# A change to a kernel

A Trainium2 kernel in Tile. Each change is traced through the code before it is run; then its result is given, and at the end why.

## The inputs

From the reference program:

~~~python
D_MODEL = 1024
BATCH = 1
SEQ = 256
DEPTH = 2
GRID_W = 64
CTX_LEN = 256
HEAD_DIM = 64
A_HEADS = 4
A_VDIM = 2 * HEAD_DIM
A_WIDTH = A_HEADS * A_VDIM
B_HEADS = 8
B_KV_HEADS = 2
B_REP = B_HEADS // B_KV_HEADS
B_WIDTH = B_HEADS * HEAD_DIM
A_Q_COLS = A_HEADS * 2 * HEAD_DIM
A_K_COLS = A_HEADS * 2 * HEAD_DIM
A_V_COLS = A_WIDTH
B_Q_COLS = B_HEADS * HEAD_DIM
B_K_COLS = B_KV_HEADS * HEAD_DIM
B_V_COLS = B_KV_HEADS * HEAD_DIM
IN_COLS = A_Q_COLS + A_K_COLS + A_V_COLS + B_Q_COLS + B_K_COLS + B_V_COLS
IN_SPLITS = (A_Q_COLS,
             A_Q_COLS + A_K_COLS,
             A_Q_COLS + A_K_COLS + A_V_COLS,
             A_Q_COLS + A_K_COLS + A_V_COLS + B_Q_COLS,
             A_Q_COLS + A_K_COLS + A_V_COLS + B_Q_COLS + B_K_COLS)
MIX_WIDTH = A_WIDTH + B_WIDTH
CONV_WIDTH = 3
MLP_HIDDEN = 4 * D_MODEL
ROPE_THETA = 10000.0
ROPE_FREQS = HEAD_DIM // 4
Q_BLOCK = 128
N_EVEN = (DEPTH + 1) // 2
N_ODD = DEPTH // 2
N_MOD = 6
EPS = 1e-6
DEPTH_2 = 1
def setup_inputs(seed=0):
    out = dict(first_inputs(seed))
    for name, value in second_inputs(seed + 1).items():
        if name != "x":
            out[name + "_2"] = value
    return out
def setup_inputs(seed=0):
    import zlib
    import numpy as np
    out = dict(_drawn_inputs(seed))
    spreads = {}
    factors = {'diff_lambda': 8.0,
     'diff_subln_g': 8.0,
     'q_norm_g': 8.0,
     'k_norm_g': 8.0,
     'conv_b': 8.0,
     'moba_q_gain_2': 5.832,
     'moba_k_gain_2': 4.59,
     'ffn_norm_g_2': 8.0,
     'peer_w_q_2': 3.982,
     'peer_sub_keys_2': 3.956,
     'peer_u_2': 4.364,
     'peer_v_2': 3.966}
    for name, (base, spread) in spreads.items():
        noise = np.random.default_rng([zlib.crc32(name.encode()), seed]).standard_normal(out[name].shape)
        drawn = base * np.exp(spread * noise) if base else spread * noise
        out[name] = __import__('jax').numpy.asarray(drawn.astype(out[name].dtype))
    for name, factor in factors.items():
        out[name] = (out[name] * factor).astype(out[name].dtype)
    return out
~~~

## The kernel

This version passes the check below. Parts that the changes do not touch are left out, as marked.

~~~python
import math
from contextlib import ExitStack, contextmanager, nullcontext
import numpy as np
import concourse.bass as bass
import concourse.tile as tile
from concourse import mybir
F32 = mybir.dt.float32
F32R = mybir.dt.float32r
BF16 = mybir.dt.bfloat16
I32 = mybir.dt.int32
U32 = mybir.dt.uint32
AF = mybir.ActivationFunctionType
OP = mybir.AluOpType
AX = mybir.AxisListType
PSUM = bass.MemoryType.PSUM
DRAM = bass.MemoryType.DRAM
D = 1024
KD = 8
S = 256
NT = 2
HID = 4096
ALPHA = float(4 ** 0.25)
EPS = 1e-6
NEG = -1e30
GRID_W = 64
LAM_INIT = 0.8 - 0.6 * math.exp(0.0)
RECT = ((0, 1, 16), (1, 2, 8), (2, 4, 5), (4, 8, 3), (8, 16, 1))
NCAND = sum((b - a) * w for a, b, w in RECT)
TL = 384
RES = 2
ALAG = 2
LEAD = 2
EARLY = 32
SPARE = 1.6
RATE = 5
HOT, LAG = 10, 8
PE = mybir.EngineType.PE
ORDERED = (mybir.EngineType.Activation, mybir.EngineType.DVE, mybir.EngineType.Pool, PE)
# ... lines 39 to 75 left out
class Net:
    def __init__(self, tc, ins, out, dbg):
        self.tc, self.nc, self.i, self.out, self.dbg = tc, tc.nc, ins, out, dbg
        self.bg = []
        self.n, self.pace, self.credit = 0, 1.2, 0.0
        self.normed = None
        self.mod, self.gate, self.loose = {}, {}, set()
    def name(self, p):
        self.n += 1
        return f"{p}{self.n}"
    def dump(self, key, ap):
        if self.dbg and key in self.dbg:
            self.nc.sync.dma_start(self.dbg[key], ap)
    def tick(self):
        self.credit += self.pace
        while self.credit >= 1.0:
            self.credit -= 1.0
            if self.bg and next(self.bg[0], 0) is None:
                self.bg.pop(0)
    def finish(self, g):
        for _ in g:
            pass
        if g in self.bg:
            self.bg.remove(g)
    def mm3(self, ps, a, b, ak, bk, start, stop):
        nc = self.nc
        nc.tensor.matmul(ps, ak(a[0]), bk(b[0]), start=start, stop=False, skip_group_check=True)
        nc.tensor.matmul(ps, ak(a[0]), bk(b[1]), start=False, stop=False, skip_group_check=True)
        self.last = nc.tensor.matmul(ps, ak(a[1]), bk(b[0]), start=False, stop=stop, skip_group_check=True)
    def slab(self, src, k0, c0, w=512, pool=None, early=False):
        nc = self.nc
        if not early:
            self.tick()
        raw = self.raw.tile([128, 2, 512], F32, name="raw")
        nc.sync.dma_start(raw[:, :, :w], src[k0 * 128:(k0 + 2) * 128, c0:c0 + w].rearrange("(k p) n -> p k n", p=128))
        pool = pool or self.wsp
        hi = pool.tile([128, 2, 512], F32R, name="whi")
        lo = pool.tile([128, 2, 512], F32R, name="wlo")
        after = None if early else self.normed
        with self.tc.issue_after(after.ins) if after else nullcontext():
            self.high = nc.scalar.activation(hi[:, :, :w], raw[:, :, :w], AF.Copy)
        self.low = nc.vector.tensor_tensor(lo[:, :, :w], raw[:, :, :w], hi[:, :, :w].bitcast(F32), op=OP.subtract)
        return hi, lo
    def split(self, full, hi, lo):
        self.rounded = self.nc.scalar.activation(hi, full, AF.Copy)
        return self.nc.vector.tensor_tensor(lo, full, hi.bitcast(F32), op=OP.subtract)
    def acc(self):
        return self.ps.tile([128, 512], F32, name="acc", bufs=4)
    def wk(self):
        return self.ps.tile([128, 512], F32, name="wk", bufs=4)
    def rsqrt(self, x, n):
        nc = self.nc
        p = self.sm
        t = p.tile([128, 16], I32, name="rs_i")
        y = p.tile([128, 16], F32, name="rs_y", bufs=8)
        z = p.tile([128, 16], F32, name="rs_z")
        nc.vector.tensor_scalar(t[:, :n], x.bitcast(I32), 1, None, op0=OP.arith_shift_right)
        nc.vector.tensor_scalar(y[:, :n].bitcast(I32), t[:, :n], -1.0, float(0x5f3759df), op0=OP.mult, op1=OP.add)
        for _ in range(3):
# ... lines 135 to 138 left out
    def rsqrt_of_sum(self, ss):
        nc = self.nc
        v = self.sm.tile([128, 1], F32, name="rv_v")
        nc.vector.tensor_scalar(v, ss, -4.0 / D, -4.0 * EPS, op0=OP.mult, op1=OP.add)
        y = self.sm.tile([128, 1], F32, name="rv_y")
        z = self.sm.tile([128, 1], F32, name="rv_z")
        q = self.sm.tile([128, 1], F32, name="rv_q")
# ... lines 146 to 148 left out
        o = self.sm.tile([128, 1], F32, name="rv_o", bufs=6)
        nc.vector.scalar_tensor_tensor(o, z, 3.0, y, op0=OP.add, op1=OP.mult)
        return o
    def rms(self, src):
        nc = self.nc
        j = self.wd.tile([128, D], BF16, name="junk", bufs=1)
        ss = self.sm.tile([128, 1], F32, name="rms_s")
        nc.scalar.activation(j, src, AF.Square, accum_out=ss)
        return self.rsqrt_of_sum(ss)
    def transpose_in(self, src, t, hT, A=None, B=None, kd=KD):
        nc = self.nc
        sl = slice(t * 128, (t + 1) * 128)
        for g in range(kd // 4):
            ks = slice(g * 4, g * 4 + 4)
            pair = isinstance(hT, tuple)
            full = self.wd.tile([128, 4, 128], F32, name="full", bufs=3) if pair else hT[:, ks, sl]
            p = self.wk()
            for k in range(4):
                nc.tensor.transpose(p[:, k * 128:(k + 1) * 128], src[:, (g * 4 + k) * 128:(g * 4 + k + 1) * 128],
                                    self.ident)
            if A is None:
# ... lines 170 to 185 left out
    def hT(self):
        return tuple(self.hp.tile([128, KD, S], F32R, name="hT", bufs=4) for _ in range(2))
    def x8(self, shape, dt=F32):
        return self.xp.tile(shape, dt, name="x8", bufs=3)
    def bcast(self, src, off, n=D, name="gb", pool=None, bufs=2):
        g = (pool or self.wd).tile([128, n], F32, name=name, bufs=bufs)
        self.nc.gpsimd.dma_start(g, bass.AP(tensor=src.tensor, offset=src.offset + off, ap=[[0, 128], [1, n]]))
        return g
    def lin_T(self, src, c0, n, acts, k=KD, skew=(), last=None, early=()):
        for c in range(0, n, 512):
            w = min(512, n - c)
            slabs = {}
            for p0 in range(0, len(acts), 2):
# ... lines 199 to 206 left out
                for k0, x in order:
# ... lines 208 to 213 left out
                    if k0 + 2 == k:
                        yield (h, t), c // 512, ps[x]
    def lin_by_tile(self, src, h, pool, n=None):
        slabs = {}
        for t in range(NT):
            for c in range(2):
                ps = self.acc()
                for k0 in range(0, KD, 2):
                    if t == 0:
                        slabs[c, k0] = self.slab(src, k0, c * 512, pool=pool if (c if n is None else len(slabs) < n) else None)
                    for kk in (k0, k0 + 1):
                        self.mm3(ps, h, slabs[c, k0], lambda a: a[:, kk, t * 128:(t + 1) * 128],
                                 lambda b: b[:, kk - k0, :], kk == 0, kk == KD - 1)
                yield t, c, ps
    def lin_F(self, hT, src, c0, first=False):
        if first:
            for (h, t), c, ps in self.lin_T(src, c0, 512, [(hT, 0), (hT, 1)], skew=(0,), early=(0,)):
                o = self.wd.tile([128, 512], F32, name="mr", bufs=2)
# ... lines 232 to 238 left out
        for k0 in range(0, KD, 2):
# ... lines 240 to 248 left out
    def ada_sums(self, l, g):
        nc = self.nc
        w, ab = self.i["ada_w"][l], self.i["ada_b"]
        self.mod[l, g] = t = self.cp.tile([128, 2, 8], F32, name=f"m{l}{g}")
        raw, stage, acc = {}, [], None
        def product(f, acc):
# ... lines 255 to 263 left out
            b = self.adp.tile([128, 512], F32, name="adab", bufs=1)[:, :256]
# ... lines 265 to 269 left out
            def gate():
                nc.vector.tensor_tensor(b, p[:, :256], b, op=OP.add)
                self.gate[l, g] = gt = self.dr.tile([D], F32, name=f"gate{l}{g}")
                for j in range(4):
                    nc.gpsimd.dma_start(gt[j * 256:(j + 1) * 256], b[32 * j:32 * j + 1, :])
            return gate
        for n in range(2 * KD + 3):
# ... lines 277 to 284 left out
            if n < 2 * KD:
                f, k = divmod(n, KD)
                raw[n] = self.adp.tile([128, 1024], F32, name="adaw", bufs=3)
# ... lines 288 to 302 left out
    def ada_products(self, l, g):
# ... lines 304 to 306 left out
        b = self.adp.tile([128, 512], F32, name="adab", bufs=1)
# ... lines 308 to 313 left out
        raw = {}
        for n in range(2 * KD + 1):
            if n < 2 * KD:
                k, f = divmod(n, 2)
                raw[n] = self.adp.tile([128, 1024], F32, name="adaw", bufs=3)
# ... lines 319 to 321 left out
            if n > 0:
                k, f = divmod(n - 1, 2)
                with self.tc.issue_after(self.last.ins):
                    for j in range(4):
                        x = nc.tensor.matmul(ps[32 * j:32 * j + 32, f * 256:(f + 1) * 256], self.cT[:, k, :],
                                             raw[n - 1][:, j * 256:(j + 1) * 256], start=(n == 1), stop=(k == KD - 1),
                                             tile_position=(0, 32 * j), skip_group_check=True)
                        self.loose.add(x.ins.name)
            if n < 2 * KD:
# ... lines 331 to 333 left out
        if g:
            gt = self.dr.tile([D], F32, name=f"gate{l}{g}")
# ... lines 336 to 340 left out
    def ada_fm(self, rows, name):
        nc = self.nc
        p = self.wk()
        for c in range(4):
            nc.tensor.transpose(p[:, c * 128:(c + 1) * 128], rows[:, c * 128:(c + 1) * 128], self.ident)
        t = self.cp.tile([128, 2, 8], F32, name=name)
        pv = p.rearrange("p (c j m) -> p m j c", c=4, j=4)
        nc.vector.tensor_copy(t.rearrange("p f (j c) -> p (f j) c", j=2), pv[:, 0, :, :])
        return t
    def add_norm(self, t, ps, gate):
        nc = self.nc
        r = self.wd.tile([128, D], F32, name="resid", bufs=RES)
        sm = self.sm.tile([128, 2], F32, name="ln_s")
# ... lines 354 to 358 left out
        nm = self.sm.tile([128, 1], F32, name="ln_m")
        nc.vector.scalar_tensor_tensor(nm, sm[:, 0:1], sm[:, 1:2], self.rD, op0=OP.add, op1=OP.mult)
        j = self.wd.tile([128, D], BF16, name="junk", bufs=1)
        ss = self.sm.tile([128, 1], F32, name="ln_q")
# ... lines 363 to 366 left out
    def affine_x(self, t, r, g, b):
        nc = self.nc
        nc.vector.tensor_tensor(self.X[:, t, :], r, g, op=OP.mult)
        nc.vector.tensor_tensor(self.X[:, t, :], self.X[:, t, :], b, op=OP.add)
    def affine_fm(self, gcol, bcol, sc, sh, name):
        nc = self.nc
        A = self.cp.tile([128, 8], F32, name=name + "A")
        B = self.cp.tile([128, 8], F32, name=name + "B")
        nc.vector.scalar_tensor_tensor(A, sc, 1.0, gcol, op0=OP.add, op1=OP.mult)
        nc.vector.scalar_tensor_tensor(B, sc, 1.0, bcol, op0=OP.add, op1=OP.mult)
        nc.vector.tensor_tensor(B, B, sh, op=OP.add)
        return A, B
    def mlp(self, l, hT, done, vectors):
        nc = self.nc
        w1, w2 = self.i["mlp_w1"][l], self.i["mlp_w2"][l]
        acc, hids = {}, {}
        def up(j):
            hid = self.x8([128, 2, 4, S], F32R)
            hids[j] = (hid[:, 0], hid[:, 1])
            for bs, ts, ps in self.lin_F(hT, w1, j * 512, first=(j == 0)):
                r = self.wd.tile([128, 512], F32, name="mr", bufs=2).rearrange("p (n t) -> p n t", n=ps.shape[1])
                nc.scalar.activation(r, ps, AF.Relu)
                nc.vector.tensor_tensor(r, r, r, op=OP.mult)
                self.split(r, hids[j][0][:, bs, ts], hids[j][1][:, bs, ts])
        def down(j, wx):
            if j == 0:
                acc.update({(c, t): self.acc() for t in range(NT) for c in range(2)})
            hid = hids.pop(j)
            slabs = {}
            if j < 7:
                order = [(k0, c, t) for k0 in (0, 2) for c in range(2) for t in range(NT)]
            else:
                order = [(k0, c, t) for t in range(NT) for c in range(2) for k0 in (0, 2)]
            for k0, c, t in order:
                if (k0, c) not in slabs:
                    slabs[k0, c] = self.slab(w2, j * 4 + k0, c * 512, pool=wx)
                s = slice(t * 128, (t + 1) * 128)
                for m in range(2):
                    kk = k0 + m
                    self.mm3(acc[c, t], hid, slabs[k0, c], lambda a: a[:, kk, s], lambda b: b[:, m, :],
                             j == 0 and kk == 0, j == 7 and kk == 3)
                if j == 7 and k0 == 2 and c == 1:
                    done(t, (acc[0, t], acc[1, t]))
        with self.tc.tile_pool(name=f"wx{l}", bufs=4, reuse_waits="tile") as wx:
            up(0)
            for j in range(8):
                if j < 7:
                    up(j + 1)
                if j == 1:
                    vectors()
                down(j, wx)
def staggered(n, first, second, lag):
    held = {}
    for k in range(n + lag):
        if k < n:
            held[k] = first(k)
        if k >= lag:
            second(k - lag, held.pop(k - lag))
def rope_apply(net, z, nh, cosT, sinT, dst, halfview, rstd=None):
    nc = net.nc
    n = nh * 64
    t1 = net.wa.tile([128, 512], F32, name="rp1", bufs=1)
    t2 = net.wa.tile([128, 512], F32, name="rp2", bufs=1)
# ... lines 430 to 448 left out
def head_rms(net, z, nh, scale=None):
    nc = net.nc
    n = nh * 64
    j = net.wa.tile([128, 512], F32, name="rp1", bufs=1)
    nc.scalar.activation(j[:, :n], z, AF.Square, scale=1.0 if scale is None else scale)
    ss = net.sm.tile([128, 8], F32, name="hss")
    nc.vector.tensor_reduce(ss[:, :nh], j[:, :n].rearrange("p (h d) -> p h d", h=nh), axis=AX.X, op=OP.add)
    nc.vector.tensor_scalar(ss[:, :nh], ss[:, :nh], 1.0 / 64, EPS, op0=OP.mult, op1=OP.add)
    r = net.rsqrt(ss[:, :nh], nh)
    if scale is not None:
        nc.vector.tensor_scalar(r, r, scale, None, op0=OP.mult)
    return r
def trans4(net, src, dst, n=4, vector=False):
    nc = net.nc
    p = net.wk()
    for k in range(n):
        nc.tensor.transpose(p[:, k * 128:(k + 1) * 128], src[:, k * 128:(k + 1) * 128], net.ident)
    p = p[:, :n * 128].rearrange("p (k t) -> p k t", k=n)
    if vector:
        nc.vector.tensor_copy(dst, p)
    else:
        nc.scalar.activation(dst, p, AF.Copy)
def softmax_rows(net, sc, e):
    nc = net.nc
    m = net.sm.tile([128, 1], F32, name="smx")
    nc.vector.tensor_reduce(m, sc, axis=AX.X, op=OP.max, negate=True)
    ss = net.sm.tile([128, 1], F32, name="sms")
    net.exp = nc.scalar.activation(e, sc, AF.Exp, bias=m, accum_out=ss)
    r = net.sm.tile([128, 1], F32, name="smr")
    nc.vector.reciprocal(r, ss)
    return r
def start(net, hL, hC):
    nc, tc, i = net.nc, net.tc, net.i
    w = i["attn_w_in"][0]
    m00 = net.cp.tile([128, 2, KD, 2], F32, name="m00")
    acts = [(hC, 0), (hC, 1), (hL, 0), (hL, 1)]
    ps = [net.acc() for _ in acts]
    with tc.tile_pool(name="start", bufs=1, reuse_waits="tile") as st:
        bias = st.tile([128, 2, KD], F32, name="bias")
        nc.gpsimd.dma_start(bias, i["k_b00"])
        sel = st.tile([128, 2], F32, name="sel")
        nc.gpsimd.dma_start(sel, i["k_sel"])
        zero = st.tile([128, 512], BF16, name="zero")
        nc.vector.memset(zero, 0.0)
        def keep_busy(n):
            p = net.wk()
            for _ in range(n):
                r = nc.tensor.matmul(p, zero[:, :128], zero, start=True, stop=True)
            return r
        f = {m: net.x8([128, KD, S]) for m in (1, 0)}
        sl, block, half, mod, idle = {}, {}, {}, {}, None
        def modulation(k):
# ... lines 501 to 503 left out
            a = st.tile([128, KD, 2, 128], F32, name="a00", bufs=3)
# ... lines 505 to 525 left out
            r = st.tile([128, 2, 128], F32, name="r00", bufs=2)
# ... lines 527 to 539 left out
        def products(k, js):
            for j in js:
                h, t = acts[j]
                s = slice(t * 128, (t + 1) * 128)
                with tc.issue_after((block[k + 1] if j < 2 else mod[k + 1]).ins) if k < KD - 1 else nullcontext():
                    net.mm3(ps[j], h, sl[k], lambda q: q[:, k, s], lambda b: b[:, k % 2, :], k == 0, k == KD - 1)
                if j == 1:
                    half[k] = net.last
# ... lines 548 to 553 left out
def first_attention(net, hL, hC, kps):
    nc, tc, i = net.nc, net.tc, net.i
    w = i["attn_w_in"][0]
    with tc.tile_pool(name="at", bufs=1, reuse_waits="tile") as ap:
        net.wa = ap
        qA = net.wd.tile([128, 4, S], F32, name="gb", bufs=2)
        kA = net.x8([128, 4, 512])
        qB = net.wd.tile([128, 4, S], F32, name="gb", bufs=2)
        kB = ap.tile([128, 2, 512], F32, name="kB")
        vA = net.x8([128, 4, 512])
        vB = ap.tile([128, 4, 128], F32, name="vB")
# ... lines 565 to 567 left out
        lv = ap.tile([128, 4, 64], F32, name="lv")
        nc.gpsimd.dma_start(lv, bass.AP(tensor=i["diff_lambda"].tensor, offset=i["diff_lambda"].offset,
                                        ap=[[0, 128], [64, 4], [1, 64]]))
        gt = ap.tile([128, NT, 6, 64], F32, name="gt")
# ... lines 572 to 584 left out
        def key_tile(h, t):
            return (2 if h is hL else 0) + t
        def qk_chunk(acts, dstq):
            for (h, t), ps in acts:
                o = net.wa.tile([128, 512], F32, name="qk_o", bufs=2)
                if h is hL:
                    rope_apply(net, ps, 8, *((net.tabs[:, t, 0, :], net.tabs[:, t, 1, :]) if dstq is kA else
                                        (gt[:, t, 4, :], gt[:, t, 5, :])), o, (2, 16))
                else:
                    nc.scalar.activation(o, ps, AF.Copy)
                kt = key_tile(h, t) if dstq is kA else t
                trans4(net, o, dstq[:, :, kt * 128:(kt + 1) * 128])
# ... lines 597 to 600 left out
        lj = ap.tile([128, 64], F32, name="lj")
        ls = ap.tile([128, 2], F32, name="ls")
# ... lines 603 to 608 left out
        nlam = ap.tile([128, 1], F32, name="nlam")
# ... lines 610 to 612 left out
        def a_weights(t, only=None):
            s = slice(t * 128, (t + 1) * 128)
            ps = {}
            def scores(h):
                e = net.wd.tile([128, 2, 512], F32, name="resid", bufs=RES)
# ... lines 618 to 624 left out
                nr = net.sm.tile([128, 1], F32, name="nr")
# ... lines 626 to 629 left out
            def turn(h, e):
                net.tick()
                ps[h] = ap.tile([128, 4, 128], F32, name="pT", bufs=4)
                trans4(net, e[:, 0, :], ps[h])
# ... lines 634 to 637 left out
        def a_out(t, ps):
# ... lines 639 to 644 left out
            j = ap.tile([128, 512], F32, name="rp1", bufs=1)
            nc.scalar.activation(j, o_ps, AF.Square)
            ss = net.sm.tile([128, 8], F32, name="hss")
# ... lines 648 to 650 left out
            o = ap.tile([128, 512], F32, name="qk_o", bufs=2)
# ... lines 652 to 656 left out
        def a_turn_out(t, o):
            s = slice(t * 128, (t + 1) * 128)
            f = ap.tile([128, 4, 128], F32, name="pT", bufs=4)
            trans4(net, o, f)
            net.split(f, yT[0][:, 0:4, s], yT[1][:, 0:4, s])
        for (h, t), c, ps in net.lin_T(w, 2048, 256, ctx + lat):
            kt = key_tile(h, t)
            rs = head_rms(net, ps[:, 0:128], 2)
            o = net.wa.tile([128, 128], F32, name="bk_o", bufs=2)
# ... lines 666 to 673 left out
            od = net.wa.tile([128, 2, 2, 64], F32, name="bk_d", bufs=2)
# ... lines 675 to 677 left out
        for (h, t), c, ps in net.lin_T(w, 1536, 512, lat):
            rs = head_rms(net, ps, 8)
            o = net.wa.tile([128, 512], F32, name="qk_o", bufs=2)
# ... lines 681 to 688 left out
        def b_scores(n):
            t, g = divmod(n, 4)
            net.tick()
            e = e_b[:, n % 2]
            sc = [net.wk(), net.acc()]
            for u in range(2):
                r = slice(64 * u, 64 * u + 64)
                nc.tensor.matmul(sc[u], qB[r, g, t * 128:(t + 1) * 128], kB[r, g // 2, :], start=True, stop=True)
            for u in range(2):
                rr = softmax_rows(net, sc[u], e[:, u, :])
                nc.vector.tensor_scalar(e[:, u, :], e[:, u, :], rr, None, op0=OP.mult)
            return e
        def b_turn(n, e):
            net.tick()
            for u in range(2):
                trans4(net, e[:, u, :], e[:, u, :].rearrange("p (k t) -> p k t", k=4), vector=(u == 1))
# ... lines 705 to 719 left out
        def out1(n, e):
            oa[1] = a_out(1, p1)
# ... lines 722 to 727 left out
        held = {}
# ... lines 729 to 737 left out
def conv_mix(net, hT, vec, yT):
# ... lines 739 to 742 left out
    with tc.tile_pool(name="cv", bufs=1, reuse_waits="tile") as cp:
        for half in range(2):
            gc = cp.tile([128, 4, S], F32, name="gc", bufs=2)
            up = cp.tile([128, 4, S + 2], F32, name="up", bufs=2)
            y = cp.tile([128, 4, S], F32, name="cy", bufs=2)
# ... lines 748 to 763 left out
def second_mixer(net, hT, rs, done, ahead):
# ... lines 765 to 767 left out
    with tc.tile_pool(name="m2", bufs=1, reuse_waits="tile") as mp:
        net.wa = mp
# ... lines 770 to 775 left out
        for a in range(2):
            for (h, t), c, ps in net.lin_T(w, 512 * a, 512, act, skew=(0,) if a == 0 else (), early=(0,) if a == 0 else ()):
                o = mp.tile([128, 512], F32, name="qk_o", bufs=2)
                dr = net.sm.tile([128, 8], F32, name="dr")
# ... lines 780 to 785 left out
        def r_scores(h):
# ... lines 787 to 794 left out
            p = mp.tile([128, 3, 128], F32, name="rp", bufs=3)
# ... lines 796 to 799 left out
        def r_out(h, p):
# ... lines 801 to 810 left out
            for t in range(NT):
                mv = net.sm.tile([128, 4, 2], F32, name="gn_m")
                for k in range(4):
                    st = net.sm.tile([128, 6], F32, name="gn_s")
                    nc.vector.bn_stats(st, o_ps[t][:, k * 128:(k + 1) * 128])
                    nc.vector.bn_aggr(mv[:, k, :], st)
                ve = net.sm.tile([128, 4], F32, name="gn_v")
# ... lines 818 to 825 left out
        mqk = mp.tile([128, 2, 4, S], F32, name="mqk")
        mv_ = mp.tile([128, NT, 512], F32, name="mvv")
        for a, g in ((0, gq), (1, gk)):
            for (h, t), c, ps in net.lin_T(w, 3072 + 512 * a, 512, act):
                hr = head_rms(net, ps, 8, rs[:, t:t + 1])
                o = mp.tile([128, 512], F32, name="qk_o", bufs=2)
# ... lines 832 to 838 left out
        aT = net.hp.tile([128, 2, 4, S], F32R, name="hT", bufs=4)
        aT = (aT[:, 0], aT[:, 1])
        o_m, b_m = [net.acc() for _ in range(NT)], {}
        def m_scores(k):
            g, t = divmod(k, NT)
            n = (t + 1) * 128
            if t == 0:
                b_m[0] = mp.tile([128, 2, 256], F32, name="bias", bufs=2)
# ... lines 847 to 855 left out
            e = mp.tile([128, 2, 256], F32, name="sme", bufs=3)[:, :, :n]
# ... lines 857 to 861 left out
        def m_turn(k, e):
            n = 2 * (k % NT + 1)
            pT = mp.tile([128, 4, 128], F32, name="pT", bufs=2)
            p = net.wk()
            for j in range(n):
                u, kt = divmod(j, n // 2)
                nc.tensor.transpose(p[:, j * 128:(j + 1) * 128], e[:, u, kt * 128:(kt + 1) * 128], net.ident)
            nc.scalar.activation(pT[:, :n, :], p[:, :n * 128].rearrange("p (k t) -> p k t", k=n), AF.Copy)
            return pT
        def m_out(k, pT):
            g, t = divmod(k, NT)
            for kt in range(t + 1):
                for u in range(2):
                    h = 2 * g + u
                    nc.tensor.matmul(o_m[t][64 * u:64 * u + 64, g * 128:(g + 1) * 128], mv_[:, kt, h * 64:h * 64 + 64],
                                     pT[:, u * (t + 1) + kt, :], start=(kt == 0), stop=(kt == t),
                                     tile_position=(0, 64 * u), skip_group_check=True)
        rg = net.lin_T(w, 2048, 1024, act)
        def gated(n):
            for _, ((h, t), c, ps) in zip(range(n or 4), rg):
                s = slice(c * 512, (c + 1) * 512)
                g = mp.tile([128, 512], F32, name="qk_o", bufs=2)
                nc.scalar.activation(g, ps, AF.Silu, scale=rs[:, t:t + 1])
                nc.vector.tensor_tensor(ro[:, t, s], ro[:, t, s], g, op=OP.mult)
        held = {}
# ... lines 887 to 896 left out
        for t in range(NT):
            f = mp.tile([128, 4, 128], F32, name="pT", bufs=2)
# ... lines 899 to 902 left out
        m = [net.wd.tile([128, D], F32, name="gb", bufs=2) for _ in range(NT)]
        sg = [net.wd.tile([128, D], F32, name="resid", bufs=RES) for _ in range(NT)]
# ... lines 905 to 910 left out
        sg = [net.wd.tile([128, D], F32, name="resid", bufs=RES) for _ in range(NT)]
# ... lines 912 to 924 left out
    with tc.tile_pool(name="wo", bufs=3, reuse_waits="tile") as wo:
# ... lines 926 to 932 left out
class Keys:
    def __init__(self, net, hT, rs, dst):
        self.net, self.hT, self.rs, self.dst = net, hT, rs, dst
        self.w = net.i["peer_w_q_2"][0]
        self.subT = net.hp.tile([128, 16, 128], F32, name="hT", bufs=4)
        net.nc.gpsimd.dma_start(self.subT, net.i["k_subT"])
        self.slabs = {c: self.load(c) for c in (0, 1)}
    def load(self, c):
        net, sl = self.net, []
        for k0 in range(0, KD, 2):
            if c == 1 and k0 < 6:
                sl.append(net.wd.tile([128, D], F32, name="gb" if k0 == 4 else "resid", bufs=2).rearrange(
                    "p (k n) -> p k n", k=2))
            elif c == 1:
                sl.append(net.wsp.tile([128, 2, 512], F32R, name="whi").bitcast(F32))
            else:
                sl.append(net.raw.tile([128, 2, 512], F32, name="raw"))
# ... lines 950 to 953 left out
        net = self.net
# ... lines 955 to 965 left out
    def pairs(self, c, hT):
        for (h, t), _, ps in self.net.lin_T(self.w, c * 512, 512, [(hT, 0), (hT, 1)]):
            self.keys(ps, t, c * 4, 4, 1.0)
    def keys(self, ps, t, m0, n, scale):
        net = self.net
        nc = net.nc
        o, q = (net.wd.tile([128, 512], F32, name="mr", bufs=2)[:, :n * 128] for _ in range(2))
        nc.scalar.activation(o, ps, AF.Copy)
        q = q.rearrange("p (n t) -> p n t", n=n)
        trans4(net, o, q, n)
        p = net.wk()[:, :n * 128]
        for m in range(n):
            nc.tensor.matmul(p[:, m * 128:(m + 1) * 128], q[:, m, :], self.subT[:, m0 + m, :], start=True, stop=True)
        nc.scalar.activation(self.dst[t][:, m0:m0 + n, :], p.rearrange("p (n k) -> p n k", n=n), AF.Copy, scale=scale)
def top16(net, sp, src, n, name, v, f, scale):
    nc = net.nc
    ix = sp.tile([128, 16], U32, name=name + "i")
    s2 = sp.tile([128, 128], F32, name="ts", bufs=2)
    nc.vector.max(v[:, 0:8], src)
    nc.vector.max_index(ix[:, 0:8], v[:, 0:8], src)
    yield 0.5
    nc.vector.match_replace(s2[:, :n], v[:, 0:8], src, -3e38)
    nc.vector.max(v[:, 8:16], s2[:, :n])
    yield 0.5
# ... lines 990 to 996 left out
def in_order(tc, engines=ORDERED, loose=()):
    traced = tc.nc.cur_bb.bb.instructions
    n = len(traced)
    yield
    last = {}
    for x in traced[n:]:
# ... lines 1003 to 1005 left out
        if e in last:
            tc.add_manual_dep(x, last[e].name, mybir.DependencyInfo(
                mybir.DependencyClass.NoSync, mybir.DependencyReason.DATA), reason="in order")
        last[e] = x
class Peer:
    def __init__(self, net, s, pools):
        self.net, self.s = net, s
        self.sp = sp = pools("route", 2)
        self.ef = [sp.tile([128, 128], F32, name=f"ef{t}", bufs=1) for t in range(NT)]
        self.v = [sp.tile([128, 8, 16], F32, name=f"v{t}", bufs=1) for t in range(NT)]
        self.iota = sp.tile([128, 128], F32, name="iota", bufs=1)
        net.nc.gpsimd.dma_start(self.iota, net.i["k_iota"])
        self.line, self.full = [], []
        self.parts = {}
        self.gated = self.active = 0
    def route(self, t, h):
        net, sp, s = self.net, self.sp, self.s
        nc = net.nc
        one = sp.tile([128, 2, 16], F32, name="one")
        two = sp.tile([128, 2, 16], F32, name="two")
        both = sp.tile([128, 2, NCAND], F32, name="both")
        cs, ci = both[:, 0, :], both[:, 1, :]
        yield from top16(net, sp, s[t][:, 2 * h, :], 128, "t1", one[:, 0, :], one[:, 1, :], 128.0)
        yield from top16(net, sp, s[t][:, 2 * h + 1, :], 128, "t2", two[:, 0, :], two[:, 1, :], None)
        o = 0
        for a, b, wd in RECT:
            n = (b - a) * wd
            nc.vector.tensor_tensor(both[:, :, o:o + n].rearrange("p m (a b) -> p m a b", b=wd),
                                    one[:, :, a:b, None].to_broadcast([128, 2, b - a, wd]),
                                    two[:, :, None, :wd].to_broadcast([128, 2, b - a, wd]), op=OP.add)
            o += n
        yield 0.8
        pos = sp.tile([128, 16], F32, name="pos")
        yield from top16(net, sp, cs, NCAND, "t3", self.v[t][:, h, :], pos, None)
        j = sp.tile([128, 16, NCAND], F32, name="ej", bufs=1)
        for k in range(16):
            nc.vector.scalar_tensor_tensor(j[:, k, :], self.iota[:, :NCAND], pos[:, k:k + 1], ci, op0=OP.is_equal,
                                           op1=OP.mult, accum_out=self.ef[t][:, h * 16 + k:h * 16 + k + 1])
            if k % 4 == 3:
                yield 0.8
    def softmax(self, t):
        nc, sp, v = self.net.nc, self.sp, self.v[t]
        m = sp.tile([128, 8], F32, name="gm")
        nc.vector.tensor_copy(m, v[:, :, 0])
        nc.vector.tensor_tensor(v, v, m[:, :, None].to_broadcast([128, 8, 16]), op=OP.subtract)
        nc.scalar.activation(v, v, AF.Exp)
        yield
        nc.vector.tensor_reduce(m, v, axis=AX.X, op=OP.add)
        nc.vector.reciprocal(m, m)
        nc.vector.tensor_tensor(v, v, m[:, :, None].to_broadcast([128, 8, 16]), op=OP.mult)
    def turn(self, t):
        net, sp = self.net, self.sp
        nc = net.nc
        x = sp.tile([128, 864], F32, name="ej", bufs=1)[:, :512].rearrange("p (a b) -> p a b", a=4)
# ... lines 1060 to 1070 left out
    def gates(self, t):
        yield from self.softmax(t)
        yield from self.turn(t)
    def masks_of(self, n):
        nc = self.net.nc
        t, m = divmod(n, 128)
        a, b = self.hot[:, n % HOT, :], self.plain[:, n % 16, :]
        col = self.col[:, t]
        if n % 4 == 0:
            nc.vector.tensor_tensor(self.plain[:, n % 16:n % 16 + 4, :],
                                    self.places[:, None, :].to_broadcast([128, 4, 128]),
                                    col[:, 1, m:m + 4, None].to_broadcast([128, 4, 128]), op=OP.is_equal)
        nc.vector.tensor_scalar(a, self.places, col[:, 0, m:m + 1], col[:, 2, m:m + 1], op0=OP.is_equal, op1=OP.mult)
        self.line.append((n, a, b))
    def gates_of(self):
        n, a, b = self.line.pop(0)
        self.done = n + 1
        if n % 4 == 0:
            self.p = self.net.wk()
        k = n % 4
        self.net.nc.tensor.matmul(self.p[:, k * 128:(k + 1) * 128], b, a, start=True, stop=True)
        if k == 3:
            self.full.append((n - 3, self.p))
    def gates_out(self):
        n, p = self.full.pop(0)
        nc, W, m = self.net.nc, self.W, self.active
        p = p.rearrange("p (t e) -> p t e", t=4)
        w = W[:, :, n:n + 4].rearrange("p e t -> p t e")
        if m < 128:
            nc.scalar.activation(w[:, :, m:], p[:, :, m:], AF.Copy)
        if m:
            nc.vector.tensor_tensor(w[:, :, :m], p[:, :, :m], w[:, :, :m], op=OP.mult)
        self.gated = n + 4
    def stream(self, s, aside=False):
        nc, us = self.net.nc, self.us
        raw = us.tile([128, 1024], F32, name="raw", bufs=3)
        nc.sync.dma_start(raw, self.net.i["k_ut"][s] if s < 128 else
                          self.net.i["peer_v_2"][0][(s - 128) * 128:(s - 127) * 128, :])
        hi = us.tile([128, 1024], F32R, name="uhi", bufs=3)
        lo = us.tile([128, 1024], F32R, name="ulo", bufs=3)
        nc.scalar.activation(hi, raw, AF.Copy)
        (nc.gpsimd if aside else nc.vector).tensor_tensor(lo, raw, hi.bitcast(F32), op=OP.subtract)
        self.parts[s] = (hi, lo)
    def first(self, b):
        net = self.net
        if b % 2 == 0:
            self.ps = net.acc()
        u = tuple(x.rearrange("p (k n) -> p k n", k=KD) for x in self.parts.pop(b))
        c = slice((b % 2) * S, (b % 2 + 1) * S)
        for k in range(KD):
            net.mm3(self.ps[:, c], u, self.h2T, lambda x: x[:, k, :], lambda x: x[:, k, :],
                    k == 0 and b % 2 == 0, k == KD - 1)
        if b % 2:
            self.outs.append((b - 1, self.ps))
    def gelu(self):
        nc, W, g = self.net.nc, self.W, self.gated
        b, ps = self.outs.pop(0)
        ps = ps.rearrange("p (e t) -> p e t", e=2)
        if g:
            x = self.tmp[b // 2 % 2]
            nc.scalar.activation(x[:, :, :g], ps[:, :, :g], AF.Gelu)
            self.late.append((W[:, b:b + 2, :g], x[:, :, :g]))
        if g < S:
            nc.scalar.activation(W[:, b:b + 2, g:], ps[:, :, g:], AF.Gelu)
        self.active = b + 2
    def times(self):
        while self.late:
            w, x = self.late.pop(0)
            self.net.nc.vector.tensor_tensor(w, w, x, op=OP.mult)
    def weights(self, e):
        net = self.net
        hi, lo = (self.wx[:, e % 4, j, :] for j in range(2))
        net.split(self.W[:, e, :], hi, lo)
        self.parts[-1 - e] = (hi, lo)
    def second(self, e):
        net = self.net
        w, v = self.parts.pop(-1 - e), self.parts.pop(128 + e)
        for t in range(NT):
            for c in range(2):
                net.mm3(self.acc[t, c], w, v, lambda x: x[:, t * 128:(t + 1) * 128],
                        lambda x: x[:, c * 512:(c + 1) * 512], e == 0, e == 127)
    def run(self, W, h2T, spill):
        net = self.net
        nc = net.nc
        self.W, self.h2T = W, h2T
        self.outs, self.late = [], []
        def work():
            for n in ORDER0:
# ... lines 1159 to 1162 left out
            g = self.gates(0)
            next(g)
            for n in range(4, 8):
                for k, cost in enumerate(self.route(1, n)):
                    if n == 4 and k in (3, 9):
                        next(g, None)
                    yield cost
            self.plain = net.x8([128, 16, 128])
            self.places = net.acc()[:, :128]
            nc.vector.tensor_copy(self.places, self.iota)
            self.tmp = [net.wk().rearrange("p (e t) -> p e t", e=2) for _ in range(2)]
        bg, credit, todo, late = work(), EARLY, list(range(S)), None
        for b in range(128):
            if b:
                credit += SPARE
            while bg and credit > 0:
                cost = next(bg, None)
                if cost is None:
                    bg, late = None, self.gates(1)
                else:
                    credit -= cost
            if b + LEAD < 256:
                self.stream(b + LEAD, not bg and b + LEAD < 128)
            self.first(b)
            if late:
                next(late, None)
            if not bg and todo is not None:
                for _ in range(RATE):
                    if todo:
                        self.masks_of(todo.pop(0))
                    if len(self.line) > LAG or not todo:
                        if self.line:
                            self.gates_of()
                            if self.full and self.done % 4 == 2:
                                self.gates_out()
                if not todo:
                    while self.line:
                        self.gates_of()
                        if self.full and (self.done % 4 == 2 or not self.line):
                            self.gates_out()
                    todo = None
            self.times()
            if len(self.outs) > 1 or b == 127:
                while self.outs:
                    self.gelu()
                    if b < 127:
                        break
        assert todo is None
        self.times()
        self.acc = {(t, c): net.acc() for t in range(NT) for c in range(2)}
# ... lines 1213 to 1215 left out
        net.X = net.xp.tile([128, NT, D], F32, name="X")
# ... lines 1217 to 1228 left out
def build(tc, ins, out, dbg=None):
    nc = tc.nc
    net = Net(tc, ins, out, dbg)
    i = ins
    with ExitStack() as es:
        def pools(st, reuse="pool"):
            return lambda name, bufs=1, **k: st.enter_context(tc.tile_pool(name=name, bufs=bufs, reuse_waits=reuse, **k))
        P = pools(es)
        net.ps = P("psum", 1, space=PSUM)
        net.xp = P("xp")
        net.dr = P("dram", 1, space=DRAM)
        e0 = ExitStack()
        P0 = pools(e0)
        net.ident = P("ident").tile([128, 128], F32, name="ident")
        net.cp = P0("const")
        net.sm = P0("small", 4)
        net.hp = P0("acts", 1)
        cp = net.cp
        net.X = net.xp.tile([128, NT, D], F32, name="X")
        net.cT = cp.tile([128, KD, 32], F32, name="cT")
        craw = cp.tile([128, KD, 2], F32, name="craw")
        nc.sync.dma_start(craw, i["k_c"])
        nc.gpsimd.memset(net.cT, 0.0)
        warm = cp.tile([128, 1], F32, name="warm")
# ... lines 1253 to 1255 left out
        net.rD = cp.tile([128, 1], F32, name="rD")
        nc.vector.memset(net.rD, -1.0 / D)
        net.eps = cp.tile([128, 1], F32, name="eps")
        nc.vector.memset(net.eps, 4.0 * EPS)
        vec = cp.tile([128, 208], F32, name="vec")
        net.adab = lambda l, g, f: vec[:, 112 + (6 * l + 2 * g + f) * 8:120 + (6 * l + 2 * g + f) * 8]
        net.ones = cp.tile([128, 32], F32, name="ones")
# ... lines 1263 to 1265 left out
        net.raw = P0("raw", 4)
        net.wsp = P0("wsp", 5)
        with ExitStack() as e1:
# ... lines 1269 to 1271 left out
            net.adp = e3.enter_context(tc.tile_pool(name="adaw", bufs=1))
            hL, hC = net.hT(), net.hT()
            kps = start(net, hL, hC)
            net.tabs = cp.tile([128, NT, 4, 64], F32, name="tabs")
            net.decay = cp.tile([128, NT, 2, 8], F32, name="decay")
            net.causal = cp.tile([128, 128], F32, name="causal")
# ... lines 1278 to 1289 left out
            net.finish(g02)
            def after_norm(l, k, AB, then=None):
                box = {}
                def vectors():
                    with tc.issue_after(net.exp.ins):
                        nc.scalar.activation(warm, warm, AF.Sqrt)
                    box["gate"] = net.bcast(net.gate[l, k + 1], 0, name="gate", bufs=1)
                    box["g"] = net.bcast(i["ln_g"], (2 * l + k) * D)
                    box["b"] = net.bcast(i["ln_b"], (2 * l + k) * D)
                def done(t, ps):
                    if t == 0:
                        box["T"] = net.hT()
                    r = net.add_norm(t, ps, box["gate"])
                    box[t] = r
                    last = net.transpose_in(r, t, box["T"], *AB())
                    if t == 1:
                        net.normed = net.rounded
                        with tc.issue_after(last.ins):
                            for tt in range(NT):
                                net.affine_x(tt, box[tt], box["g"], box["b"])
                                net.dump(f"x{2 * l + k + 1}_{tt}", net.X[:, tt, :])
                                if then:
                                    then(tt)
                return box, done, vectors
            def out_proj(src, yT, done, vectors, bufs):
                vectors()
                with tc.tile_pool(name="wo", bufs=bufs, reuse_waits="tile") as wo:
                    got = []
                    for t, c, ps in net.lin_by_tile(src, yT, wo):
                        got.append(ps)
                        if c == 1:
                            done(t, got[-2:])
            m01, m02 = net.mod[0, 1], net.mod[0, 2]
            A, B = net.affine_fm(gcol(0, 0), bcol(0, 0), m02[:, 0, :], m01[:, 1, :], "af0")
            box, done, vectors = after_norm(0, 0, lambda: (A, B))
            out_proj(i["attn_w_out"][0], yT, done, vectors, 4)
            g10, g11, g12 = (net.ada_sums(1, g) for g in range(3))
            net.bg, net.pace = [g10, g11, g12], 0.75
            af1 = []
            def AB1():
                if not af1:
                    net.finish(g10)
                    m10 = net.mod[1, 0]
                    af1.append(net.affine_fm(gcol(0, 1), bcol(0, 1), m10[:, 1, :], m10[:, 0, :], "af1"))
                return af1[0]
            hT = box["T"]
            box, done, vectors = after_norm(0, 1, AB1)
            net.mlp(0, hT, done, vectors)
            net.scr = net.dr.tile([8, 128, TL], F32, name="scr")
            rb = net.wd.tile([33, 8], F32, name="rb", bufs=1)
            nc.vector.memset(rb, NEG)
            nc.gpsimd.dma_start(rb[0:32, :], i["rel_bias_2"])
            oh = net.wd.tile([128, 512], F32, name="mr", bufs=2)[:33, :TL]
            nc.gpsimd.dma_start(oh, i["k_oh"])
            p = net.wk()
            nc.tensor.matmul(p[0:8, :TL], rb, oh, start=True, stop=True)
            bt = net.wd.tile([128, 512], F32, name="mr", bufs=2)[:8, :TL]
            nc.scalar.activation(bt, p[0:8, :TL], AF.Copy)
            row = net.dr.tile([8, TL], F32, name="row")
# ... lines 1349 to 1356 left out
            A, B = net.affine_fm(gcol(1, 0), bcol(1, 0), m12[:, 0, :], m11[:, 1, :], "af2")
            A1, B1 = A, B
            box, done, vectors = after_norm(1, 0, lambda: (A1, B1))
            out_proj(i["conv_w_out"][0], yT, done, vectors, 4)
            tail = {}
            rs = net.sm.tile([128, NT], F32, name="rs_in", bufs=1)
            def scale1(t):
                nc.vector.tensor_copy(rs[:, t:t + 1], net.rms(net.X[:, t, :]))
            A2 = cp.tile([128, 8], F32, name="af3A")
            B2 = cp.tile([128, 8], F32, name="af3B")
# ... lines 1367 to 1369 left out
            hT = box["T"]
            box, done, vectors = after_norm(1, 1, lambda: (A2, B2), scale1)
            net.mlp(1, hT, done, vectors)
            rs2 = net.sm.tile([128, NT], F32, name="rs_peer", bufs=1)
            spill = net.dr.tile([S, D], F32, name="spill")
            ones = cp.tile([128, 128], F32, name="ones128")
            nc.vector.memset(ones, 1.0)
            def done2(t):
                net.dump(f"x5_{t}", net.X[:, t, :])
                nc.scalar.dma_start(spill[t * 128:(t + 1) * 128, :], net.X[:, t, :])
                if t == 0:
                    tail["T"] = net.hp.tile([128, KD, S], F32, name="hT", bufs=4)
                last = net.transpose_in(net.X[:, t, :], t, tail["T"], vec[:, 104:112])
                with tc.issue_after(last.ins), tc.issue_after(net.shifted.ins):
                    nc.vector.tensor_copy(rs2[:, t:t + 1], net.rms(net.X[:, t, :]))
                    diag = net.wd.tile([128, 512], F32, name="mr", bufs=2)[:, :128]
                    nc.vector.tensor_scalar(diag, net.ident, rs2[:, t:t + 1], None, op0=OP.mult)
                p = net.wk()[:, :128]
                nc.tensor.matmul(p, ones, diag, start=True, stop=True)
                tail["r", t] = p
            def operand():
                lo = net.xp.tile([128, KD, S], F32R, name="X")
                tail["h2T"] = (net.x8([128, KD, S], F32R), lo)
                for t in range(NT):
                    sl = slice(t * 128, (t + 1) * 128)
                    for g in range(2):
                        ks = slice(g * 4, g * 4 + 4)
                        full = net.wd.tile([128, 4, 128], F32, name="full", bufs=3)
                        nc.vector.tensor_tensor(full, tail["T"][:, ks, sl],
                                                tail["r", t][:, None, :].to_broadcast([128, 4, 128]), op=OP.mult)
                        net.split(full, tail["h2T"][0][:, ks, sl], lo[:, ks, sl])
            P2 = pools(es, "tile")
            def ahead():
                sc = [net.x8([128, 16, 128]) for _ in range(NT)]
                tail["keys"] = Keys(net, tail["T"], rs2, sc)
                tail["peer"] = Peer(net, sc, lambda n, bufs: P2(n, bufs, side="right"))
                tail["keys"].scores(0, 0, 2)
                for _ in tail["peer"].route(0, 0):
                    pass
            e3.close()
            second_mixer(net, box["T"], rs, done2, ahead)
            pr = tail["peer"]
            pr.us = P2("stream", 1, side="right")
# ... lines 1413 to 1422 left out
        W = P2("weights", 1).tile([128, 128, S], F32, name="W")
        with in_order(tc):
            pr.run(W, tail["h2T"], spill)
_INS = ['x', 'ada_w', 'ada_b', 'attn_w_in', 'attn_w_out', 'diff_lambda', 'diff_subln_g', 'q_norm_g', 'k_norm_g',
        'conv_w_in', 'conv_w_out', 'mlp_w1', 'mlp_w2', 'ln_g', 'ln_b', 'w_in_2', 'ret_w_branch_2', 'moba_q_gain_2',
        'moba_k_gain_2', 'moba_w_branch_2', 'rel_bias_2', 'w_out_2', 'ffn_norm_g_2', 'peer_w_q_2', 'peer_v_2']
def arrays(i):
# ... lines 1430 to 1442 left out
def kernel(**inputs):
# ... lines 1444 to 1447 left out
    for n, a in arrays(inputs).items():
        ins[f"in_{n}"] = a
        aps[n] = nc.dram_tensor(f"in_{n}", a.shape, mybir.dt.from_np(a.dtype), kind="ExternalInput").ap()
    out = nc.dram_tensor("out_0_dram", (1, S, D), F32, kind="ExternalOutput").ap()
# ... lines 1452 to 1456 left out
~~~

## The check

Each version is built for the chip and then run in the instruction-level simulator with its race detector on. The run must end, and the outputs must be finite and agree with the reference within bounds. A version can fail by a data race, a semaphore race, a deadlock, NaN or inf, wrong values, a read of memory that it has not written, or a refusal by the build. The simulator fills memory that was never written with NaN and refuses most reads of bytes that still belong to an earlier tile. Tile gives a tile its slot at its first write; tiles of one tag take their slots in the order in which the code first writes them, while other ready work may be reordered; a deadlock over slots is found when the kernel is built.

## Change 1, to the kernel above

~~~diff
--- before.py
+++ after.py
@@ -33,6 +33,7 @@
 EARLY = 32
 SPARE = 1.6
 RATE = 5
+SLOW = 3
 HOT, LAG = 10, 8
 PE = mybir.EngineType.PE
 ORDERED = (mybir.EngineType.Activation, mybir.EngineType.DVE, mybir.EngineType.Pool, PE)
@@ -79,6 +80,7 @@
         self.bg = []
         self.n, self.pace, self.credit = 0, 1.2, 0.0
         self.normed = None
+        self.ahead = {}
         self.mod, self.gate, self.loose = {}, {}, set()
     def name(self, p):
         self.n += 1
@@ -103,6 +105,8 @@
         nc.tensor.matmul(ps, ak(a[0]), bk(b[1]), start=False, stop=False, skip_group_check=True)
         self.last = nc.tensor.matmul(ps, ak(a[1]), bk(b[0]), start=False, stop=stop, skip_group_check=True)
     def slab(self, src, k0, c0, w=512, pool=None, early=False):
+        if (src.tensor.name, k0, c0) in self.ahead:
+            return self.ahead.pop((src.tensor.name, k0, c0))
         nc = self.nc
         if not early:
             self.tick()
@@ -376,7 +380,7 @@
         nc.vector.scalar_tensor_tensor(B, sc, 1.0, bcol, op0=OP.add, op1=OP.mult)
         nc.vector.tensor_tensor(B, B, sh, op=OP.add)
         return A, B
-    def mlp(self, l, hT, done, vectors):
+    def mlp(self, l, hT, done, vectors, then):
         nc = self.nc
         w1, w2 = self.i["mlp_w1"][l], self.i["mlp_w2"][l]
         acc, hids = {}, {}
@@ -414,6 +418,10 @@
                     up(j + 1)
                 if j == 1:
                     vectors()
+                if j == 7 and then:
+                    src, c0 = then
+                    for k0 in range(0, KD, 2):
+                        self.ahead[src.tensor.name, k0, c0] = self.slab(src, k0, c0, early=True)
                 down(j, wx)
 def staggered(n, first, second, lag):
     held = {}
@@ -1015,7 +1023,7 @@
         self.v = [sp.tile([128, 8, 16], F32, name=f"v{t}", bufs=1) for t in range(NT)]
         self.iota = sp.tile([128, 128], F32, name="iota", bufs=1)
         net.nc.gpsimd.dma_start(self.iota, net.i["k_iota"])
-        self.line, self.full = [], []
+        self.line, self.full, self.wait = [], [], 0
         self.parts = {}
         self.gated = self.active = 0
     def route(self, t, h):
@@ -1185,9 +1193,13 @@
                 self.stream(b + LEAD, not bg and b + LEAD < 128)
             self.first(b)
             if late:
-                next(late, None)
+                if self.wait in (0, 3, 7):
+                    while self.full:
+                        self.gates_out()
+                    next(late, None)
+                self.wait += 1
             if not bg and todo is not None:
-                for _ in range(RATE):
+                for _ in range(RATE if len(todo) < S - 6 * SLOW else SLOW):
                     if todo:
                         self.masks_of(todo.pop(0))
                     if len(self.line) > LAG or not todo:
@@ -1334,7 +1346,7 @@
                 return af1[0]
             hT = box["T"]
             box, done, vectors = after_norm(0, 1, AB1)
-            net.mlp(0, hT, done, vectors)
+            net.mlp(0, hT, done, vectors, (i["conv_w_in"][0], 1024))
             net.scr = net.dr.tile([8, 128, TL], F32, name="scr")
             rb = net.wd.tile([33, 8], F32, name="rb", bufs=1)
             nc.vector.memset(rb, NEG)
@@ -1369,7 +1381,7 @@
                 nc.vector.tensor_tensor(B2, bcol(1, 1), vec[:, 96:104], op=OP.mult)
             hT = box["T"]
             box, done, vectors = after_norm(1, 1, lambda: (A2, B2), scale1)
-            net.mlp(1, hT, done, vectors)
+            net.mlp(1, hT, done, vectors, None)
             rs2 = net.sm.tile([128, NT], F32, name="rs_peer", bufs=1)
             spill = net.dr.tile([S, D], F32, name="spill")
             ones = cp.tile([128, 128], F32, name="ones128")
~~~

### Trace

1. The diff in order.
- `SLOW = 3`: a new constant.
- `self.ahead = {}` in `Net`: a dict of slab pairs.
- `slab`: a lookup on `(src.tensor.name, k0, c0)` that returns before `tick`, the DMA and the casts.
- `mlp(..., then)`: at `j == 7`, four slabs are made from `self.wsp` (tags `whi`, `wlo`) and `self.raw` (tag `raw`), before `down(7)`.
- `Peer.__init__`: `self.wait = 0`.
- `run`: `next(late)` only at counts 0, 3 and 7, after emptying `self.full` through `gates_out`. This touches PSUM tag `wk`.
- `run`: 3 masks per trip at first, then 5. This touches `hot`, `plain`, `wk` and `W`.
- Two call sites: `(i["conv_w_in"][0], 1024)` for layer 0 and `None` for layer 1.

2. Are the early slabs' slots obtainable? `net.raw = P0("raw", 4)` and `net.wsp = P0("wsp", 5)`. The loop has `k0` = 0, 2, 4, 6, so it takes four `whi`, four `wlo` and four `raw`. Earlier `wsp` holders in this region are the slabs of `up(7)`, traced at j = 6, ahead of the new block. Their matmuls need `hT` and `wk` slots, both served by work traced earlier. `down(6)` is also traced before. `down(7)` takes its slabs with `pool=wx`, so only `raw` is shared there, and an early `raw` frees after its two casts. Those casts wait for `up(7)` to release `wsp`, never for `down(7)`. No cycle follows from the printed lines.

3. Who writes and reads the early slabs? `nc.sync.dma_start(raw...)`, the ScalarE Copy into `hi` and the VectorE subtract into `lo` are the ordinary slab lines with `w=512`, so all of `[128, 2, 512]` is written. With `early=True`, `after` is None, so the cast hangs on no normalisation. The operands keep the dtypes and memories of every other slab. A popped pair is complete under the same data.

4. Could the key return the wrong slab? The key leaves out the layer offset and width. Only `conv_w_in` with c0 = 1024 is inserted, and `pop` removes it on use. `mlp_w1[l]` and `mlp_w2[l]` have other tensor names, so `down(7)` cannot match. Whether `conv_mix` asks for column 1024 first is in left-out lines; the weight has three 1024-column parts there, and the first tile allocated is `gc`. If another chunk came first, one `wsp` slot would remain until the four were used. The printed lines do not show such an order.

5. Do skipped ticks starve `ada_sums`? At most four ticks at pace 0.75, or 3 steps, are lost. Each generator has 19 loop trips (`2 * KD + 3`), about 57 in all. MLP 0 requests 8·4 slabs per side at least, with `up` ticking on most of 64 and `down` on 64, giving roughly 90 credits, besides `net.finish(g10)`. The generators end inside MLP 0, before the conversion to pops matters. `self.high` and `self.low` become older instructions for any left-out reader; an ordering edge from an older instruction cannot point backward.

6. The new rate, run by hand. Let trip w count from the trip in which `bg` becomes None. `len(todo)` starts at 256 and the threshold is 256 − 18 = 238. Lengths 256, 253, 250, 247, 244, 241, 238 all take 3, since 238 is not below 238. So w0 to w6 make 21 masks, and from w7 each trip makes 5. The line exceeds 8 at the ninth mask: w2 does gate n=0, w3 n=1..3, w4 n=4..6, w5 n=7..9, w6 n=10..12.

7. Ring overwrite? `hot` has index `n % HOT` with 10 entries; when mask n is written at most 8 older ones wait, so n−10 has already been gated. `plain` groups of four start at multiples of 4; writing n..n+3 replaces n−16..n−13, consumed earlier. The trip rate does not alter the lag. Closed.

8. PSUM `wk` slots: four, of which `self.tmp` keeps two. At w3, n=0 is in one open tile and `full` is empty, so at least one slot is free for `turn`. At w5, n=7 completes a tile, n=8 opens one, and done = 10 triggers `gates_out`. At w6, n=11 completes group 8 and n=12 opens another; done = 13, so `full` holds group 8. At w7 the drain emits `gates_out` for group 8 before `next(late)`: tmp 2, open tile 1, one for `turn`. Without it a fifth would be asked for. If the left-out `turn` held a tile from w3 to w7, n=4 would wait for group 0, whose `gates_out` depends only on n=0..3 and sits on ScalarE and VectorE with nothing before it that needs n=4. No cycle is shown even then.

9. Does the extra `gates_out` upset a later one? After the drain `full` is empty; n=13 gives done = 14 and `if self.full` fails. n=15 fills group 12 and n=17 (done 18) evacuates it. Groups leave in order, so `self.gated = n + 4` still rises by 4. For `W`, `gates_out` multiplies experts below `active` and copies above, and `gelu` writes tokens at or above `gated` and queues the product below it. Both use emission-time values, so an earlier evacuation remains consistent. Pending products cover tokens below the old `gated`, disjoint from n..n+3.

10. Are the gates of tile 1 ready? `gates(0)` receives three `next` calls, so three suffice for `gates(1)`: counts 0, 3, 7. `masks_of` reads `self.col[:, 1]` from n = 128. By the start of w7 only 21 masks exist, and 128 comes at about w28. `x` under tag `ej` (bufs=1) may live from w3 to w7, but no route follows once `bg` has ended. The `gm` tile has no rival either.

11. Does the loop finish before `assert todo is None`? Trips are now 7 + 235/5 = 54, against 52. The start depends on left-out costs: about 15 routes near 7 to 9.4 units each, less 32 credit, at 1.6 per block, gives b of about 46 to 68, ending near 100 to 122. That is below 128 by this estimate; the exact costs are left out.

12. Forecast. No certain fault was found. The riskiest new access is the `wk` tile of `turn` at w7, closed by `while self.full: self.gates_out()`; next is the four-slab hold on `wsp`, closed by its earlier holders all being traced before it. The remaining doubt lies in the unseen `conv_mix` order and the route costs. A pass is expected.

Verdict before the run: it passes the check (chance of passing: 83 in 100).

### Result

The version passed the check. It also gave the right result on a Trainium2 chip.

## Why change 1 passed

A near version deadlocked:

~~~text
DeadlockException: Deadlock detected!
Tile wk_12550 (needed by I-12551, InstMatmult from kernel.py::1076) is waiting for a slot of tag 'wk' (without tag= or offset=, a tile's tag is its name) of pool 'psum' (bufs=4); all of that tag's slots are held by wk_12237, wk_12238, wk_12472, wk_12515.
Tile raw_12712 (needed by I-12713, InstDMACopy from kernel.py::1115) is waiting for a slot of tag 'raw' (without tag= or offset=, a tile's tag is its name) of pool 'stream' (bufs=3); all of that tag's slots are held by raw_12572, raw_12618, raw_12664.
If the tiles on a line above must be live at the same time, raise bufs= for their tag or give some of them another tag.
[cut]
~~~

From that version to this one:

~~~diff
--- before.py
+++ after.py
@@ -1195,4 +1195,6 @@
             if late:
                 if self.wait in (0, 3, 7):
+                    while self.full:
+                        self.gates_out()
                     next(late, None)
                 self.wait += 1
~~~

The risky place is the third `next(late, None)`, at `self.wait` 7. `wk` has `bufs=4` and `self.tmp` keeps two. Counting from the trip in which `bg` ends, the first seven trips write three masks each. By the end of the seventh, gates 0 to 12 are emitted. Group 8 is then complete in `self.full`, its evacuation due only at `done` 14, and gate 12 has opened another tile. All four slots are taken.

The near version differs only by lacking `while self.full: self.gates_out()`. Its message shows this state: `wk_12237` and `wk_12238` are likely the two `tmp` tiles, `wk_12472` and `wk_12515` likely groups 8 and 12. `wk_12550` is wanted by the matmul at line 1076, which lies in `turn`: its left-out lines 1060 to 1070 stand eight lines lower in this version. At counts 0 and 3 `self.full` is empty, so the added lines act only at 7.

Under `in_order` that PE matmul precedes gate 13, and group 8's evacuation comes after `turn`'s work on its engines; the stalled `raw_12712` follows from the stall. Draining first puts the evacuation ahead and frees the slot.

The earlier kernel called `next(late)` in its first three trips, when at most gates 0 and 1 existed and no group was full. The rule, four slots with per-engine order, comes from the code and the message.

The trace in hindsight. The forecast was right. Step 8 decided it: its count at the eighth trip (two `tmp`, full group 8, open group 12, one for `turn`) matches the four held tiles and the one that waits.

Step 5 is false: "up ticking on most of 64 and down on 64, giving roughly 90 credits". Each side makes 8·4 = 32 slabs, so at most 64 ticks at 0.75 give 48. That is below its own 57 trips, so "The generators end inside MLP 0" does not follow.

Step 4 rested on the left-out `conv_mix`, step 8 on the left-out `turn`, step 11 on guessed route costs. The pass settles that the build found no slot cycle and that `assert todo is None` held.

To carry over. When a change slows a stream that holds PSUM tiles or moves another user of the same tag, recount the slots held at each new call, including full tiles whose evacuation is emitted only later in a per-engine ordered program.
